# A change to a kernel

A Trainium2 kernel in Tile. Each change is traced through the code before it is run; then its result is given, and at the end why.

## The inputs

From the reference program:

~~~python
D_MODEL = 1024
BATCH = 1
SEQ = 256
DEPTH = 1
DEC_BATCH = 1
DEC_SEQ = 512
PAST_LEN = 128
RW = D_MODEL // 2
RN = 64
RH = RW // RN
DECAY_LORA = 64
AAA_LORA = 64
GATE_LORA = 160
GN_EPS = 64e-5
GW = D_MODEL - RW
GH = 4
GV = GW // GH
GK = GV // 2
GK_LORA = 16
GATE_NORM = 16.0
CHUNK = 64
GLA_EPS = 1e-5
R_COLS = 3 * RW + 2 * DECAY_LORA + 2 * AAA_LORA + GATE_LORA
G_COLS = 2 * GH * GK + GH * GV + GK_LORA + GH * GV
N_IN = R_COLS + G_COLS
N_MEM = 256
X_HEADS = 4
X_HD = D_MODEL // X_HEADS
D_FF = 4 * D_MODEL
NORM_EPS = 1e-6
kernel_name = 'hymba_rwkv7_gla_sandwich_encoder'
~~~

The reference program's inputs, by name, type and shape:

~~~text
x_prompt: float32 [1, 256, 1024]
x_sample: float32 [1, 512, 1024]
mem_prompt: float32 [1, 256, 1024]
mem_sample: float32 [1, 256, 1024]
g_mix_pre: float32 [1, 1024]
w_in: float32 [1, 1024, 3504]
mu_prev: float32 [1, 1952]
mu_next: float32 [1, 1952]
w0_f: float32 [1, 512]
w2_f: float32 [1, 64, 512]
w0_b: float32 [1, 512]
w2_b: float32 [1, 64, 512]
a0_f: float32 [1, 512]
a2_f: float32 [1, 64, 512]
a0_b: float32 [1, 512]
a2_b: float32 [1, 64, 512]
g2: float32 [1, 160, 512]
k_k: float32 [1, 512]
k_a: float32 [1, 512]
r_k: float32 [1, 8, 64]
lnx_w: float32 [1, 512]
lnx_b: float32 [1, 512]
gk2_f: float32 [1, 16, 256]
gkb_f: float32 [1, 256]
gk2_b: float32 [1, 16, 256]
gkb_b: float32 [1, 256]
gla_norm_w: float32 [1, 128]
w_out: float32 [1, 1024, 1024]
g_mix_post: float32 [1, 1024]
g_x_pre: float32 [1, 1024]
g_mem: float32 [1, 1024]
wq_x: float32 [1, 1024, 1024]
wkv_x: float32 [1, 1024, 2048]
wo_x: float32 [1, 1024, 1024]
g_x_post: float32 [1, 1024]
g_ffn_pre: float32 [1, 1024]
w_ff1: float32 [1, 1024, 4096]
w_ff2: float32 [1, 4096, 1024]
g_ffn_post: float32 [1, 1024]
~~~

## The kernel

This version passes the check below. Parts that the changes do not touch are left out, as marked.

~~~python
from contextlib import ExitStack
import concourse.bass as bass
import concourse.tile as tile
from concourse import mybir
from concourse.masks import make_identity
from concourse._compat import with_exitstack
F32 = mybir.dt.float32
F32R = mybir.dt.float32r
AF = mybir.ActivationFunctionType
ALU = mybir.AluOpType
PSUM = bass.MemoryType.PSUM
DRAM = bass.MemoryType.DRAM
PE = mybir.EngineType.PE
P = 128
D = 1024
KD = 8
T = 768
SEQS = ((0, 512), (512, 256))
NCH = 12
RW = 512
R_COLS = 1952
DFF = 4096
WBUFS = 3
X_SCALE = 256 ** -0.5
E_HALF = 0.6065306597126334
@with_exitstack
def kernel_body(ctx: ExitStack, tc: tile.TileContext, I, y_prompt, y_sample, stop=None, dbg=None):
# ... lines 28 to 30 left out
    pool = nc.gpsimd
    pe = nc.tensor
    dbg = dbg or {}
    def dma(out, in_):
        return nc.sync.dma_start(out=out, in_=in_)
    def order_after(ins, prev):
        if prev is not None:
            tc.add_manual_dep(
                ins.ins,
                prev.ins.name,
                mybir.DependencyInfo(mybir.DependencyClass.NoSync, mybir.DependencyReason.DATA),
                reason="psum group order",
            )
        return ins
    x_in = (I["x_sample"][0], I["x_prompt"][0])
    y_out = (y_sample[0], y_prompt[0])
    def x_rows(i):
        return x_in[0][i * P:(i + 1) * P, :] if i < 4 else x_in[1][(i - 4) * P:(i - 3) * P, :]
    def y_rows(i):
        return y_out[0][i * P:(i + 1) * P, :] if i < 4 else y_out[1][(i - 4) * P:(i - 3) * P, :]
    cp = ctx.enter_context(tc.tile_pool(name="cp", bufs=1))
    hp = ctx.enter_context(tc.tile_pool(name="hp", bufs=1))
    wp = ctx.enter_context(tc.tile_pool(name="wp", bufs=2))
    dp = ctx.enter_context(tc.tile_pool(name="dp", bufs=1, space=DRAM))
    ps = ctx.enter_context(tc.tile_pool(name="ps", bufs=1, space=PSUM))
    def psd(name):
        return ps.tile([P, 512], F32, tag="d", bufs=2, name=name)
    def psm(name):
        return ps.tile([P, 512], F32, tag="m", bufs=2, name=name)
    def psc(name):
        return ps.tile([P, 512], F32, tag="c", bufs=2, name=name)
    def psy(name):
        return ps.tile([P, 512], F32, tag="y", bufs=2, name=name)
    hT_hi = hp.tile([P, KD, T], F32R, tag="hh", name="hT_hi")
    hT_lo = hp.tile([P, KD, T], F32R, tag="hl", name="hT_lo")
    np1_cm = tc.tile_pool(name="np1", bufs=1)
    np1 = np1_cm.__enter__()
    xts = [np1.tile([P, D], F32, name=f"xt{i}") for i in range(6)]
    g_mix = np1.tile([P, D], F32, name="g_mix")
    for i, xt in enumerate(xts):
        dma(xt, x_rows(i))
        if i == 0:
            dma(g_mix, I["g_mix_pre"].broadcast_to([P, D]))
    ident = cp.tile([P, P], F32, name="ident")
    make_identity(nc, ident)
    ones_bd = cp.tile([P, P], F32, name="ones_bd")
# ... lines 77 to 79 left out
    ones_f = cp.tile([P, P], F32, name="ones_f")
    dve.memset(ones_f, 1.0)
    neg_half = cp.tile([P, 1], F32, name="neg_half")
    dve.memset(neg_half, -0.5)
    eps_kk = cp.tile([P, 1], F32, name="eps_kk")
    dve.memset(eps_kk, 1e-12)
    eps_gn = cp.tile([P, 1], F32, name="eps_gn")
    dve.memset(eps_gn, 64e-5)
    eps_gla = cp.tile([P, 1], F32, name="eps_gla")
    dve.memset(eps_gla, 1e-5)
    def tri_mask(name, cmp, step):
        m = cp.tile([P, 64], F32, name=name)
        pool.memset(m, 1.0)
        pool.affine_select(out=m[0:64, :], in_=m[0:64, :], compare_op=cmp, fill=0.0, base=0,
                           pattern=[[step, 64]], channel_multiplier=-step)
        dma(m[64:128, :], m[0:64, :])
        return m
    def bc(ap, n):
        return ap.unsqueeze(1).broadcast_to([ap.shape[0], n, ap.shape[1]])
    def fl(ap):
        return ap.rearrange("p a b -> p (a b)")
    def bl(ap, n):
        return ap.unsqueeze(2).broadcast_to([ap.shape[0], ap.shape[1], n])
    m_incl = (tri_mask("m_incl_f", ALU.is_ge, 1), tri_mask("m_incl_b", ALU.is_ge, -1))
    m_strict = (tri_mask("m_strict_f", ALU.is_gt, 1), tri_mask("m_strict_b", ALU.is_gt, -1))
    m_gla = cp.tile([P, 64], F32, name="m_gla")
    dma(m_gla[0:64, :], m_incl[0][0:64, :])
    dma(m_gla[64:128, :], m_incl[1][64:128, :])
    scan_mask = cp.tile([P, T], mybir.dt.bfloat16, name="scan_mask")
    dve.memset(scan_mask, 1.0)
    dve.memset(scan_mask[:, 0:T:64], 0.0)
    def split(hi, lo, src, lo_eng=None):
        act.activation(out=hi, in_=src, func=AF.Copy)
        (lo_eng or pool).tensor_tensor(out=lo, in0=src, in1=hi, op=ALU.subtract)
    nraw = [0]
    def load_split(src, hi, lo, lo_eng=None):
        for c0 in range(0, src.shape[-1], 512):
            cs = slice(c0, min(c0 + 512, src.shape[-1]))
            with tc.high_priority():
                raw = wp.tile([P, 512], F32, tag=("wr", "wh", "wl")[nraw[0] % 3], bufs=WBUFS, name="raw")[:, 0:cs.stop - c0]
                nraw[0] += 1
                dma(raw, src[:, cs])
                split(hi[:, cs], lo[:, cs], raw, lo_eng)
    def rstd_of(sp, src, eps, n, tag, junk=None):
        if junk is None:
            junk = sp.tile([P, n], F32, tag=tag + "j", bufs=1, name="junk")
        ss = sp.tile([P, 1], F32, tag=tag + "s", bufs=4, name="ss")
        act.activation(out=junk, in_=src, func=AF.Square, accum_out=ss)
        ms = sp.tile([P, 1], F32, tag=tag + "m", bufs=4, name="ms")
        pool.tensor_scalar(out=ms, in0=ss, scalar1=1.0 / n, scalar2=eps, op0=ALU.mult, op1=ALU.add)
        rs = sp.tile([P, 1], F32, tag=tag + "r", bufs=4, name="rs")
        pool.tensor_tensor(out=rs, in0=ms, in1=neg_half, op=ALU.pow)
        return rs
    def gain_row(sp, name, tag="grow"):
        g = sp.tile([P, D], F32, tag=tag, bufs=1, name="grow")
        dma(g, I[name].broadcast_to([P, D]))
        return g
    def pre_norm(sp, xt, tag, g, xn=None, junk=None):
        rs = rstd_of(sp, xt, 1e-6, D, tag, junk)
        if xn is None:
            xn = sp.tile([P, D], F32, tag=tag + "xn", bufs=2, name="xn")
        dve.scalar_tensor_tensor(out=xn, in0=xt, scalar=rs, in1=g, op0=ALU.mult, op1=ALU.mult)
        return xn
    def to_channels(xn, i, hi, lo, psf=psm):
        ts_ = slice(i * P, (i + 1) * P)
        for k0 in range(0, KD, 4):
            pt = psf("ptr")
            for k in range(4):
                pe.transpose(out=pt[:, k * P:(k + 1) * P], in_=xn[:, (k0 + k) * P:(k0 + k + 1) * P], identity=ident)
            pt = pt.rearrange("p (k x) -> p k x", k=4)
            act.activation(out=hi[:, k0:k0 + 4, ts_], in_=pt, func=AF.Copy)
            dve.tensor_tensor(out=lo[:, k0:k0 + 4, ts_], in0=pt, in1=hi[:, k0:k0 + 4, ts_], op=ALU.subtract)
    def load_block(parts, m, kd=KD, tag="w", kg=4, bufs=WBUFS, raw_bufs=WBUFS, pool_=None):
        sp = pool_ or wp
        res = []
        for k0 in range(0, kd, kg):
            with tc.high_priority():
                raw = sp.tile([P, kg, m], F32, tag=tag + "r", bufs=raw_bufs, name="wraw")
                for src, c0 in parts:
                    dma(raw[:, :, c0:c0 + src.shape[-1]], src[k0 * P:(k0 + kg) * P, :].rearrange("(k p) c -> p k c", p=P))
                hi = sp.tile([P, kg, m], F32R, tag=tag + "h", bufs=bufs, name="whi")
                lo = sp.tile([P, kg, m], F32R, tag=tag + "l", bufs=bufs, name="wlo")
                split(hi, lo, raw)
                res += [(hi[:, k, :], lo[:, k, :]) for k in range(kg)]
        return res
    def mm3(out, pairs):
        n = 3 * len(pairs)
        i = 0
        for (ah, al), (bh, bl) in pairs:
            for a, b in ((ah, bh), (ah, bl), (al, bh)):
                pe.matmul(out=out, lhsT=a, rhs=b, start=(i == 0), stop=(i == n - 1))
                i += 1
    def channels_product(w, m, hi, lo, seqs=SEQS, wc0=0):
        res = []
        for c0, n in seqs:
            pd = psd("pd")
            mm3(pd[0:m, 0:n], [((wh[:, wc0:wc0 + m], wl[:, wc0:wc0 + m]),
                                (hi[:, k, c0:c0 + n], lo[:, k, c0:c0 + n])) for k, (wh, wl) in enumerate(w)])
            res.append((c0, n, pd))
        return res
    for i, xt in enumerate(xts):
        to_channels(pre_norm(np1, xt, "n", g_mix), i, hT_hi, hT_lo)
    cv = cp.tile([P, P], F32, name="cv")
    mu0 = cp.tile([P, 16], F32, name="mu0")
    ka1 = cp.tile([P, 4], F32, name="ka1")
    rows = np1.tile([P, P], F32, name="rows")
# ... lines 186 to 188 left out
    def vec_rows(name, src, n):
        col[name] = nrow[0]
        dma(rows[nrow[0]:nrow[0] + n, :], src.rearrange("(b p) -> b p", p=P))
        nrow[0] += n
# ... lines 193 to 197 left out
        vec_rows(v, I[v][0], 4)
    vec_rows("r_k", I["r_k"][0].rearrange("h d -> (h d)"), 4)
    col["gkb"] = nrow[0]
    dma(rows[nrow[0]:nrow[0] + 4, 0:64], I["gkb_f"][0].rearrange("(h d) -> h d", d=64))
    dma(rows[nrow[0]:nrow[0] + 4, 64:128], I["gkb_b"][0].rearrange("(h d) -> h d", d=64))
    nrow[0] += 4
    vec_rows("gla_norm_w", I["gla_norm_w"][0], 1)
    assert nrow[0] <= P
    t = psm("cvp")
    pe.transpose(out=t[:, 0:P], in_=rows, identity=ident)
    dve.tensor_copy(out=cv, in_=t[:, 0:P])
    def cvc(name, i=0):
        return cv[:, col[name] + i:col[name] + i + 1]
    dve.tensor_tensor(out=mu0, in0=cv[:, col["mu_prev"]:col["mu_prev"] + 16],
                      in1=cv[:, col["mu_next"]:col["mu_next"] + 16], op=ALU.add)
    dve.tensor_scalar(out=mu0, in0=mu0, scalar1=-1.0, scalar2=1.0, op0=ALU.mult, op1=ALU.add)
    dve.tensor_scalar(out=ka1, in0=cv[:, col["k_a"]:col["k_a"] + 4], scalar1=-1.0, scalar2=1.0,
                      op0=ALU.mult, op1=ALU.add)
    np1_cm.__exit__(None, None, None)
    if "hT_hi" in dbg:
        dma(dbg["hT_hi"], hT_hi.bitcast(F32))
        dma(dbg["hT_lo"], hT_lo.bitcast(F32))
    if stop == "norm":
        return
    w_in = I["w_in"][0]
    lora = dp.tile([4, 5, P, T], F32, name="lora")
    gz = dp.tile([4, P, T], F32, name="gz")
    def w_cols(c0, n):
        return w_in[:, c0:c0 + n]
    def shift_evac(res, mu, dst, m=P):
        for c0, n, pd in res:
          with tc.high_priority():
            act.activation(out=dst(c0, n), in_=pd[0:m, 0:n], func=AF.Copy, scale=mu0[0:m, mu:mu + 1])
            o = dst(c0 + 1, n - 1)
            dve.scalar_tensor_tensor(out=o, in0=pd[0:m, 0:n - 1], scalar=cvc("mu_prev", mu)[0:m, :],
                                     in1=o, op0=ALU.mult, op1=ALU.add)
            o = dst(c0, n - 1)
            dve.scalar_tensor_tensor(out=o, in0=pd[0:m, 1:n], scalar=cvc("mu_next", mu)[0:m, :],
                                     in1=o, op0=ALU.mult, op1=ALU.add)
    with tc.tile_pool(name="lp", bufs=1) as lp:
        w2s = lp.tile([P, RW], F32, name="w2s")
        a2s = lp.tile([P, RW], F32, name="a2s")
        g2a = lp.tile([P, RW], F32, name="g2a")
        g2b = lp.tile([32, RW], F32, name="g2b")
        gk2s = lp.tile([48, 4, P], F32, name="gk2s")
        dma(w2s[0:64, :], I["w2_f"][0])
        dma(w2s[64:128, :], I["w2_b"][0])
        dma(a2s[0:64, :], I["a2_f"][0])
        dma(a2s[64:128, :], I["a2_b"][0])
        dma(g2a, I["g2"][0][0:128, :])
        dma(g2b, I["g2"][0][128:160, :])
        dma(gk2s[32:48, :, 0:64], I["gk2_f"][0].rearrange("r (h d) -> r h d", d=64))
        dma(gk2s[32:48, :, 64:128], I["gk2_b"][0].rearrange("r (h d) -> r h d", d=64))
        small = []
        for i, parts in enumerate((
            [(w_cols(1536, 128), 0)],
            [(w_cols(1664, 128), 0)],
            [(w_cols(1792, 128), 0)],
            [(w_cols(1920, 32), 0), (w_cols(2976, 16), 32)],
        )):
            m = 48 if i == 3 else P
            w = load_block(parts, m)
            st = lp.tile([m, T], F32, name=f"small{i}")
            shift_evac(channels_product(w, m, hT_hi, hT_lo), 12 + i,
                       lambda c0, n: st[:, c0:c0 + n], m)
            small.append(st)
        act.activation(out=small[0], in_=small[0], func=AF.Tanh)
        act.activation(out=small[2], in_=small[2], func=AF.Sigmoid)
        act.activation(out=small[3][0:32, :], in_=small[3][0:32, :], func=AF.Sigmoid)
        for p in range(4):
            cs = slice(p * P, (p + 1) * P)
            for kind in (0, 2):
                ots = [lp.tile([P, T], F32, tag="lo", bufs=6, name="lo_t") for _ in range(2)]
                wt, xt = (w2s, small[0]) if kind < 2 else (a2s, small[1])
                for c0, n in SEQS:
                    pts = [psm("lops"), psc("lops")]
                    for d, hs in enumerate((slice(0, 64), slice(64, 128))):
                        pe.matmul(out=pts[d][:, 0:n], lhsT=wt[hs, cs], rhs=xt[hs, c0:c0 + n], start=True, stop=True)
                    for d in range(2):
                        act.activation(out=ots[d][:, c0:c0 + n], in_=pts[d][:, 0:n], func=AF.Sigmoid,
                                       bias=cvc(("w0_f", "w0_b", "a0_f", "a0_b")[kind + d], p))
                for d in range(2):
                    dma(lora[p, kind + d], ots[d])
            ots = [lp.tile([P, T], F32, tag="lo", bufs=6, name="lo_t") for _ in range(2)]
            for c0, n in SEQS:
                pt, pz = psy("lops"), psd("gzps")
                pe.matmul(out=pt[:, 0:n], lhsT=g2a[:, cs], rhs=small[2][:, c0:c0 + n], start=True, stop=False)
                pe.matmul(out=pt[:, 0:n], lhsT=g2b[:, cs], rhs=small[3][0:32, c0:c0 + n], start=False, stop=True)
                pe.matmul(out=pz[:, 0:n], lhsT=gk2s[32:48, p, :], rhs=small[3][32:48, c0:c0 + n], start=True, stop=True)
                dve.tensor_copy(out=ots[0][:, c0:c0 + n], in_=pt[:, 0:n])
                dve.tensor_scalar(out=ots[1][:, c0:c0 + n], in0=pz[:, 0:n], scalar1=cvc("gkb", p), scalar2=None, op0=ALU.add)
            dma(lora[p, 4], ots[0])
            dma(gz[p], ots[1])
    if "lora" in dbg:
        dma(dbg["lora"], lora)
        dma(dbg["gz"], gz)
    if stop == "lora":
        return
    tc.keep_in_program_order(act.preload_act_table_set("natural_log_exp_and_others"))
    mixd = dp.tile([KD, P, T], F32, name="mixd")
    bond = dp.tile([4, P, T], F32, name="bond")
    ld = [dp.tile([32, 4, NCH, 32], F32, name=f"ld{d}") for d in range(2)]
    qd = [dp.tile([32, 4, NCH, 32], F32, name=f"qd{d}") for d in range(2)]
    td = [dp.tile([32, 4, NCH, 32], F32, name=f"td{d}") for d in range(2)]
    def slot(d, c):
        first, n = (0, 8) if c < 8 else (8, 4)
        i = (c - first) if d == 0 else (first + n - 1 - c)
        if i < 4:
            return 4 * i + (0 if c < 8 else 2) + d
        return 16 + 2 * (i - 4) + d
    def runs(chunks, d):
        out = []
        for c in chunks:
            s_ = slot(d, c)
            if out and out[-1][0] + len(out[-1][1]) == c and (
                    len(out[-1][1]) < 2 or s_ - out[-1][1][-1] == out[-1][1][1] - out[-1][1][0]):
                out[-1][1].append(s_)
            else:
                out.append((c, [s_]))
        res = []
        for c, sl in out:
            st = sl[1] - sl[0] if len(sl) > 1 else 1
            end = sl[-1] + (1 if st > 0 else -1)
            res.append((c, len(sl), slice(sl[0], None if end < 0 else end, st)))
        return res
    gqk = dp.tile([4, P, T], F32, name="gqk")
    ggd = dp.tile([4, P, T], F32, name="ggd")
    gvd = dp.tile([T, 512], F32, name="gvd")
    kvk = dp.tile([KD, P, 512], F32, name="kvk")
    kvv = dp.tile([4, P, D], F32, name="kvv")
    mems = (I["mem_sample"][0], I["mem_prompt"][0])
    wkv = I["wkv_x"][0]
    rkvd = dp.tile([2, 3, P, T], F32, name="rkvd")
    with tc.tile_pool(name="mp", bufs=1) as mp:
        ar, bkt, rbk, tts, tdz, px = [], [], [], [], [], []
        for d in range(2):
            ar.append(mp.tile([P, NCH, 3, 64], F32, name=f"ar{d}"))
            bkt.append(mp.tile([P, NCH, 2, 64], F32, name=f"bkt{d}"))
            rbk.append(mp.tile([P, NCH, P], F32, name=f"rbk{d}"))
            for i in range(2):
                t = mp.tile([P, NCH, 64], F32, name=f"tt{i}{d}")
                pool.memset(t, 0.0)
                tts.append(t)
            t = mp.tile([P, NCH, 32], F32, name=f"tdz{d}")
            pool.memset(t, 0.0)
            tdz.append(t)
            t = mp.tile([P, NCH, 65], F32, name=f"px{d}")
            pool.memset(t, 1.0)
            px.append(t)
        xv = mp.tile([P, 24, 2, 64], F32, name="xv")
        snf = mp.tile([P, 32, 32], F32, name="snf")
        sn = snf[0:112]
        sqf = mp.tile([P, 32, 32], F32, name="sqf")
        sq = sqf[0:112]
        sxf = mp.tile([P, 32, 32], F32, name="sxf")
        sx = sxf[0:112]
        stmp = mp.tile([112, 256], F32, name="stmp")
        pool.memset(sn, 0.0)
        def pt_(tag, shape=None, bufs=1):
            return mp.tile(shape or [P, T], F32, tag=tag, bufs=bufs, name=tag)
        def v3(ap, lo=0, hi=P):
            return ap[lo:hi, :].rearrange("p (c t) -> p c t", t=64)
        HS = (slice(0, 64), slice(64, 128))
        def rkv_block(p, i, dst):
            c0, mu = ((512, 4), (0, 0), (1024, 8))[i]
            w = load_block([(w_cols(c0 + p * P, P), 0)], P)
            shift_evac(channels_product(w, P, hT_hi, hT_lo), mu + p, dst)
        def rkv_early(p, i):
            ot = pt_("gd")
            rkv_block(p, i, lambda c, n: ot[:, c:c + n])
            dma(rkvd[p - 2, i], ot)
        def rkv(p):
            r_, k_ = pt_("r"), pt_("k")
            v_ = pt_("v", [P, T + 128])
            pool.memset(v_[:, 0:64], 0.0)
            pool.memset(v_[:, T + 64:T + 128], 0.0)
            for i, (t_, o) in enumerate(((k_, 0), (r_, 0), (v_, 64))):
                if p < 2:
                    rkv_block(p, i, lambda c, n: t_[:, o + c:o + c + n])
                else:
                    dma(t_[:, o:o + T], rkvd[p - 2, i])
            return dict(p=p, r=r_, k=k_, v=v_)
        def head_sums(src, fn):
            for c0, n in SEQS:
                pt = psm("hsum")
                pe.matmul(out=pt[:, 0:n], lhsT=ones_bd, rhs=src[:, c0:c0 + n], start=True, stop=True)
                fn(c0, n, pt)
        def decays(st, d):
# ... lines 386 to 405 left out
        def bk_of(pinv, nka, kd):
            b_ = mp.tile([P, NCH, 2, 64], F32, tag="bk", bufs=2, name="bk")
            dve.tensor_tensor(out=b_[0:64, :, 0, :], in0=v3(nka, 0, 64), in1=v3(pinv, 0, 64), op=ALU.mult)
            pool.tensor_tensor(out=b_[64:128, :, 1, :], in0=v3(nka, 64), in1=v3(pinv, 64), op=ALU.mult)
            dve.tensor_tensor(out=b_[0:64, :, 1, :], in0=v3(kd, 0, 64), in1=v3(pinv, 0, 64), op=ALU.mult)
            pool.tensor_tensor(out=b_[64:128, :, 0, :], in0=v3(kd, 64), in1=v3(pinv, 64), op=ALU.mult)
            return b_
        def lower(st, d):
            kkp, b_ = pt_("wa"), st["bk"][d]
            dve.tensor_tensor(out=v3(kkp), in0=v3(st["kk"]), in1=px[d][:, :, d:64 + d], op=ALU.mult)
            lt = mp.tile([P, NCH, 64], F32, tag="lsb", bufs=2, name="lsb")
            for c0, n in ((0, 8), (8, 4)):
                pm = psm("low").rearrange("p (c x) -> p c x", x=64)
                for c in range(n):
                    for h, hs in enumerate(HS):
                        pe.matmul(out=pm[hs, c, :], lhsT=b_[hs, c0 + c, h, :], rhs=v3(kkp, hs.start, hs.stop)[:, c0 + c, :],
                                  start=True, stop=True)
                act.activation(out=lt[:, c0:c0 + n, :], in_=pm[:, 0:n, :], func=AF.Copy)
            for j in range(4):
                dma(ld[d][:, j], lt[j * 32:(j + 1) * 32, :, (j % 2) * 32:(j % 2) * 32 + 32])
            st["lts"].append(lt)
        def prep(st):
            p = st["p"]
            kk, wa = pt_("kk"), pt_("wa")
            act.activation(out=wa, in_=st["k"], func=AF.Square, scale=cvc("k_k", p))
            dve.tensor_scalar(out=kk, in0=st["k"], scalar1=cvc("k_k", p), scalar2=None, op0=ALU.mult)
            head_sums(wa, lambda c0, n, pt: act.activation(out=wa[:, c0:c0 + n], in_=pt[:, 0:n], func=AF.Ln, bias=eps_kk))
            act.activation(out=wa, in_=wa, func=AF.Exp, scale=-0.5)
# ... lines 434 to 437 left out
            pcs = st["pcs"] = mp.tile([P, 24], F32, tag="pcs", bufs=2, name="pcs")
            for d in range(2):
# ... lines 440 to 444 left out
                for c, n, sl in runs(range(NCH), d):
                    pool.tensor_scalar(out=pcs[:, sl], in0=px[d][:, c:c + n, 64 if d == 0 else 0], scalar1=1.0, scalar2=None,
                                       op0=ALU.mult)
        def bonus(st):
            p, kds = st["p"], st["kds"]
            dve.scalar_tensor_tensor(out=kds, in0=kds, scalar=cvc("r_k", p), in1=st["r"], op0=ALU.mult, op1=ALU.mult)
            head_sums(kds, lambda c0, n, pt: dve.tensor_tensor(
                out=kds[:, c0:c0 + n], in0=pt[:, 0:n], in1=st["v"][:, 64 + c0:64 + c0 + n], op=ALU.mult))
            dma(bond[p], kds)
        GROUPS = ((0, 0), (1, 4), (0, 8), (1, 8), (0, 4), (1, 0))
        def ar_group(st, d, c):
            cs = slice(c, c + 4)
            ts_ = slice(c * 64, c * 64 + 256)
            kk, r_, a_ = st["kk"][:, ts_], st["r"][:, ts_], ar[d]
            dve.tensor_tensor(out=a_[0:64, cs, 0, :], in0=v3(kk, 0, 64), in1=px[d][0:64, cs, d:64 + d], op=ALU.mult)
            pool.tensor_tensor(out=a_[64:128, cs, 2, :], in0=v3(kk, 64), in1=px[d][64:128, cs, d:64 + d], op=ALU.mult)
            pool.tensor_tensor(out=a_[:, cs, 1, :], in0=v3(r_), in1=px[d][:, cs, 1 - d:65 - d], op=ALU.mult)
        def scores(b_, d, c):
            a_, cs = ar[d], slice(c, c + 4)
            sa = psc("sca").rearrange("p (u x) -> p u x", u=4)
            sb = psc("scb").rearrange("p (u x) -> p u x", u=4)
            for u in range(4):
                pe.matmul(out=sa[:, u, :], lhsT=fl(b_[0:64, c + u]), rhs=fl(a_[0:64, c + u, 0:2, :]),
                          start=True, stop=True)
                pe.matmul(out=sb[:, u, :], lhsT=fl(b_[64:128, c + u]), rhs=fl(a_[64:128, c + u, 1:3, :]),
                          start=True, stop=True)
            dve.tensor_tensor(out=a_[64:128, cs, 0, :], in0=sa[64:128, :, 0:64], in1=bc(m_strict[d][64:128, :], 4), op=ALU.mult)
            dve.tensor_tensor(out=rbk[d][:, cs, 0:64], in0=sa[:, :, 64:128], in1=bc(m_incl[d], 4), op=ALU.mult)
            dve.tensor_tensor(out=a_[0:64, cs, 2, :], in0=sb[0:64, :, 64:128], in1=bc(m_strict[d][0:64, :], 4), op=ALU.mult)
            dve.tensor_tensor(out=rbk[d][:, cs, 64:128], in0=sb[:, :, 0:64], in1=bc(m_incl[d], 4), op=ALU.mult)
            for h in range(2):
                pt = psc("bktp")[:, 0:256].rearrange("p (c x) -> p c x", c=4)
                for u in range(4):
                    pe.transpose(out=pt[:, u, :], in_=fl(b_[HS[h], c + u]), identity=ident[HS[h], HS[h]])
                act.activation(out=bkt[d][:, cs, h, :], in_=pt, func=AF.Copy)
        def inverses(st):
            flat = fl
            tt = st["tt"] = tts[st["p"] % 2::2]
            dma(sn[0:48], ld[0].rearrange("s b c t -> (b c) s t"))
# ... lines 484 to 500 left out
            for d in range(2):
                for j in range(4):
                    rs = slice(j * 32, j * 32 + 32)
                    dma(tt[d][rs, :, (j % 2) * 32:(j % 2) * 32 + 32], qd[d][:, j])
                    if j % 2 == d:
                        dma(tdz[d][rs], td[d][:, j])
        def join(st):
            tt, lts = st["tt"], st["lts"]
            fts = []
            for d in range(2):
                o1 = 32 - 32 * d
                pm = psc("merge1")[:, 0:NCH * 32].rearrange("p (c x) -> p c x", x=32)
                for c in range(NCH):
                    for hs in HS:
                        pe.matmul(out=pm[hs, c, :], lhsT=lts[d][hs, c, :], rhs=tdz[d][hs, c, :], start=True, stop=True)
                ft = sqf[:, 12 * d:12 * d + 12, :]
                for h in (0, 64):
                    act.activation(out=ft[h + o1:h + o1 + 32], in_=pm[h + o1:h + o1 + 32], func=AF.Copy)
                fts.append(ft)
            for d in range(2):
                o0, o1 = 32 * d, 32 - 32 * d
                pn = psc("merge2")[:, 0:NCH * 32].rearrange("p (c x) -> p c x", x=32)
                for c in range(NCH):
                    for h in (0, 64):
                        ks_ = slice(h + o1, h + o1 + 32)
                        pe.matmul(out=pn[h + o0:h + o0 + 32, c, :], lhsT=fts[d][ks_, c, :], rhs=tt[d][ks_, c, o1:o1 + 32],
                                  start=True, stop=True)
                for h in (0, 64):
                    dve.tensor_copy(out=tt[d][h + o0:h + o0 + 32, :, o1:o1 + 32], in_=pn[h + o0:h + o0 + 32])
        def products(st):
# ... lines 531 to 537 left out
            for w0 in range(0, 13, 4):
                nw = min(4, 13 - w0)
                pv = psc("pv").rearrange("p (w x) -> p w x", x=P)
                for w in range(w0, w0 + nw):
                    pe.transpose(out=pv[:, w - w0, :], in_=v_[:, w * 64:w * 64 + 128], identity=ident)
                for d in range(2):
                    for c, n, sl in runs([w for w in range(w0, w0 + nw) if w < NCH], d):
# ... lines 545 to 547 left out
        def recurrence(st):
            pcs, tt = st["pcs"], st["tt"]
            yb = st["yb"] = (psy("ys"), psy("yp"))
            last = [None, None]
            count = [0, 0]
            total = (2 * (8 * 2 * 2 - 2), 2 * (4 * 2 * 2 - 2))
            def ymm(seq, **kw):
                ins = pe.matmul(start=(count[seq] < 2), stop=(count[seq] >= total[seq] - 2), **kw)
                last[seq] = order_after(ins, last[seq])
                count[seq] += 1
            def evac(h, out, in_):
                if h == 0:
                    act.activation(out=out, in_=in_, func=AF.Copy)
                else:
                    dve.tensor_copy(out=out, in_=in_)
            for i in range(8):
# ... lines 564 to 567 left out
                rh = mp.tile([P, 4, 64], F32, tag="rh", bufs=1, name="rh")
                for h, hs in enumerate(HS):
                    pr = psc("rhs").rearrange("p (u x) -> p u x", x=64)
                    for u, (s_, d, c) in enumerate(units):
                        pe.matmul(out=pr[hs, u, :], lhsT=ar[d][:, c, 2 * h, :], rhs=xv[:, base + u, h, :], start=True, stop=True)
                    evac(h, rh[hs, 0:nu], pr[hs, 0:nu])
                sp_ = mp.tile([P, 4, 64], F32, tag="sp", bufs=1, name="sp")
                if i > 0:
                    for u, (s_, d, c) in enumerate(units):
                        for h, hs in enumerate(HS):
                            ymm(s_, out=yb[s_][hs, (c - 8 * s_) * 64:(c - 8 * s_) * 64 + 64], lhsT=xv[hs, base + u, h, :],
                                rhs=ar[d][hs, c, 1, :])
                    if nn:
                        for h, hs in enumerate(HS):
                            pool.tensor_tensor(out=sp_[hs, 0:nn], in0=xv[hs, base:base + nn, h, :],
                                               in1=bl(pcs[hs, base:base + nn], 64), op=ALU.mult)
                for h, hs in enumerate(HS):
                    pu = psc("u").rearrange("p (u x) -> p u x", x=64)
                    for u, (s_, d, c) in enumerate(units):
                        pe.matmul(out=pu[hs, u, :], lhsT=tt[d][hs, c, :], rhs=rh[hs, u, :], start=True, stop=True)
                    evac(h, xv[hs, base:base + nu, h, :], pu[hs, 0:nu])
                if nn:
                    pss = psc("s").rearrange("p (u x) -> p u x", x=64)
                    for u, (s_, d, c) in enumerate(units[0:nn]):
                        for h, hs in enumerate(HS):
                            pe.matmul(out=pss[hs, u, :], lhsT=bkt[d][:, c, h, :], rhs=xv[:, base + u, h, :],
                                      start=True, stop=True)
                    t1 = mp.tile([P, 4, 64], F32, tag="rh", bufs=1, name="t1")
                    dve.tensor_tensor(out=t1[:, 0:nn], in0=pss[:, 0:nn], in1=bl(pcs[:, base:base + nn], 64), op=ALU.mult)
                    for h, (hs, eng) in enumerate(zip(HS, (dve, pool))):
                        to = xv[hs, nb:nb + nn, h, :]
                        if i > 0:
                            eng.tensor_tensor(out=to, in0=t1[hs, 0:nn], in1=sp_[hs, 0:nn], op=ALU.add)
                        else:
                            eng.tensor_scalar(out=to, in0=t1[hs, 0:nn], scalar1=1.0, scalar2=None, op0=ALU.mult)
                for u, (s_, d, c) in enumerate(units):
                    for h in range(2):
                        ymm(s_, out=yb[s_][HS[h], (c - 8 * s_) * 64:(c - 8 * s_) * 64 + 64],
                            lhsT=xv[:, base + u, h, :], rhs=rbk[d][:, c, h * 64:h * 64 + 64])
        def finish(st):
            p, yb = st["p"], st["yb"]
            pa, pb = pt_("wc"), pt_("wb")
            for s_, (c0, n) in enumerate(SEQS):
                act.activation(out=pa[:, c0:c0 + n], in_=yb[s_][:, 0:n], func=AF.Copy)
            head_sums(pa, lambda c0, n, pt: dve.scalar_tensor_tensor(
# ... lines 613 to 626 left out
        def gla_dense(g, i):
# ... lines 628 to 630 left out
            for c, n, pd in channels_product(w, P, hT_hi, hT_lo):
                with tc.high_priority():
                    act.activation(out=ot[:, c:c + n], in_=pd[:, 0:n], func=AF.Copy)
            if g < 3:
# ... lines 635 to 637 left out
            for c, n in SEQS:
                pt = psd("gvt")
                for j in range(0, n, P):
                    pe.transpose(out=pt[:, j:j + P], in_=ot[:, c + j:c + j + P], identity=ident)
                with tc.high_priority():
                    dve.tensor_copy(out=vt[:, c:c + n], in_=pt[:, 0:n])
            dma(gvd.rearrange("(j p) e -> p j e", p=P)[:, :, i * P:(i + 1) * P], vt.rearrange("p (j e) -> p j e", e=P))
        def gla_head(h, slot_):
            odd = h % 2
            qs, ks, z = slot_(0), slot_(14 if odd else 1), slot_(15 if odd else 2)
            hr = slice((h % 2) * 64, (h % 2) * 64 + 64)
            for half in (slice(0, 64), slice(64, 128)):
                dma(qs[half], gqk[h // 2, hr])
                dma(ks[half], gqk[2 + h // 2, hr])
# ... lines 652 to 654 left out
            vd = slot_(8, 2).rearrange("p (c e) -> p c e", e=P)
            for half in (slice(0, 64), slice(64, 128)):
                dma(vd[half], gvd.rearrange("(c s) e -> s c e", s=64)[:, :, h * P:(h + 1) * P])
            e1, b16 = slot_(3), slot_(4)
# ... lines 659 to 670 left out
            dec = mp.tile([P, NCH], F32, tag="dec", bufs=2, name="dec")
            pool.tensor_scalar(out=dec[0:64], in0=g3(eb[0:64])[:, :, 63], scalar1=1.0, scalar2=None, op0=ALU.mult)
            pool.tensor_scalar(out=dec[64:128], in0=g3(eb[64:128])[:, :, 0], scalar1=1.0, scalar2=None, op0=ALU.mult)
            dve.tensor_tensor(out=ks, in0=ks, in1=ei, op=ALU.mult)
            dve.scalar_tensor_tensor(out=qs, in0=qs, scalar=0.125, in1=eb, op0=ALU.mult, op1=ALU.mult)
# ... lines 676 to 678 left out
            for c0, n in SEQS:
                pf, pb_ = psd("gsf"), psd("gsb")
                for c in range(0, n, 64):
                    cc = slice(c0 + c, c0 + c + 64)
                    pe.matmul(out=pf[0:64, c:c + 64], lhsT=ks[0:64, cc], rhs=qs[0:64, cc], start=True, stop=True)
                    pe.matmul(out=pb_[64:128, c:c + 64], lhsT=ks[64:128, cc], rhs=qs[64:128, cc], start=True, stop=True)
                dve.tensor_tensor(out=g3(at[0:64, c0:c0 + n]), in0=g3(pf[0:64, 0:n]), in1=bc(m_gla[0:64], n // 64), op=ALU.mult)
                dve.tensor_tensor(out=g3(at[64:128, c0:c0 + n]), in0=g3(pb_[64:128, 0:n]), in1=bc(m_gla[64:128], n // 64),
                                  op=ALU.mult)
            kt = slot_(5).rearrange("p (c e) -> p c e", e=P)
            for c0, n in SEQS:
                pt = psd("gkt")
                for j in range(0, n, P):
                    pe.transpose(out=pt[:, j:j + P], in_=kdec[:, c0 + j:c0 + j + P], identity=ident)
                act.activation(out=kt[:, c0 // P:(c0 + n) // P, :], in_=pt[:, 0:n].rearrange("p (j x) -> p j x", x=P), func=AF.Copy)
            sg = slot_(10, 2).rearrange("p (c e) -> p c e", e=P)
            pds = {}
            for c0 in range(0, NCH, 4):
                for par in range(2):
                    pt = psd("gds").rearrange("p (c e) -> p c e", e=P)
                    for c in (c0 + par, c0 + par + 2):
                        rs = slice(par * 64, par * 64 + 64)
                        pe.matmul(out=pt[:, (c - c0) // 2, :], lhsT=kt[rs, c // 2, :], rhs=vn[rs, c // 2, :], start=True, stop=True)
                        pds[c] = pt[:, (c - c0) // 2, :]
                    act.activation(out=sg[:, c0 + par:c0 + 4:2, :], in_=pt[:, 0:2, :], func=AF.Copy)
# ... lines 704 to 715 left out
            for c0, n in SEQS:
                po = psd("go")
                prev = None
                for c in range(0, n, 64):
                    cc = (c0 + c) // 64
                    tk = slice(c0 + c, c0 + c + 64)
                    prev = order_after(pe.matmul(out=po[:, c:c + 64], lhsT=st[:, cc, :], rhs=qs[:, tk],
                                                 start=(c == 0), stop=False), prev)
                    prev = order_after(pe.matmul(out=po[:, c:c + 64], lhsT=vd[:, cc, :], rhs=at[:, tk],
                                                 start=False, stop=(c == n - 64)), prev)
                act.activation(out=oa[:, c0:c0 + n], in_=po[:, 0:n], func=AF.Copy)
            act.activation(out=ob, in_=oa, func=AF.Square)
            for c0, n in SEQS:
                pt = psd("gsum")
                pe.matmul(out=pt[:, 0:n], lhsT=ones_f, rhs=ob[:, c0:c0 + n], start=True, stop=True)
                act.activation(out=ob[:, c0:c0 + n], in_=pt[:, 0:n], func=AF.Ln, bias=eps_gla, scale=1.0 / 128)
            act.activation(out=ob, in_=ob, func=AF.Exp, scale=-0.5)
# ... lines 733 to 742 left out
        def memory_blocks():
            mh = hp.tile([P, KD, 512], F32R, tag="hh", name="mem_hi")
            ml = hp.tile([P, KD, 512], F32R, tag="hl", name="mem_lo")
            g, *xts = (fl(t) for t in (sxf, snf, sqf))
            junk = mp.tile([P, D], F32, tag="bk", bufs=2, name="junk")
            dma(g, I["g_mem"].broadcast_to([P, D]))
            for i in range(4):
                xt = xts[i % 2]
                dma(xt, mems[i // 2][(i % 2) * P:(i % 2) * P + P, :])
                pre_norm(mp, xt, "mn", g, xt, junk)
                to_channels(xt, i, mh, ml, psd)
            for b in range(16):
                w = load_block([(wkv[:, b * P:(b + 1) * P], 0)], P)
                (_, _, pd), = channels_product(w, P, mh, ml, seqs=((0, 512),))
                if b >= KD:
                    ot = pt_("gd")
                    with tc.high_priority():
                        act.activation(out=ot[:, 0:512], in_=pd, func=AF.Copy)
                    pd = psd("kvt")
                    for j in range(4):
                        pe.transpose(out=pd[:, j * P:(j + 1) * P], in_=ot[:, j * P:(j + 1) * P], identity=ident)
                ot = pt_("r")[:, 0:512]
                with tc.high_priority():
                    act.activation(out=ot, in_=pd, func=AF.Copy)
                if b < KD:
# ... lines 768 to 775 left out
        def ahead(p):
            st = rkv(p)
            with tc.high_priority(offset=2000):
                prep(st)
                bonus(st)
                inverses(st)
            return st
        st, prev = ahead(0), None
        for f, i, j in early.pop(0):
            f(i, j)
        for p in range(npair):
            cur = st
            with tc.high_priority(offset=4000):
                products(cur)
                join(cur)
# ... lines 791 to 797 left out
            elif p == 2:
                ga = hp.tile([P, 8 * T], F32, tag="hh", name="gla_a")
                gb = hp.tile([P, 8 * T], F32, tag="hl", name="gla_b")
                for h in range(4):
                    gla_head(h, lambda i, n=1: (ga if i < 8 else gb)[:, (i % 8) * T:(i % 8 + n) * T])
            else:
                memory_blocks()
            with tc.high_priority(offset=4000):
                recurrence(cur)
            prev = cur
# ... lines 808 to 817 left out
    x1d = dp.tile([T, D], F32, name="x1d")
    x2d = dp.tile([T, D], F32, name="x2d")
    def load_half(sp, w, c0, kd=KD, kg=2, bufs=4):
        return load_block([(w[:, c0:c0 + 512], 0)], 512, kd=kd, tag="W", kg=kg, bufs=bufs, raw_bufs=2, pool_=sp)
    def tokens_product(w, hi, lo, i, kd=KD):
        pd = psd("pd")
        ts_ = slice(i * P, (i + 1) * P)
        mm3(pd, [((hi[:, k, ts_], lo[:, k, ts_]), w[k]) for k in range(kd)])
        return pd
    def post_norm(sp, mo, g, res, out):
        rs = rstd_of(sp, mo, 1e-6, D, "pn")
        dve.scalar_tensor_tensor(out=mo, in0=mo, scalar=rs, in1=g, op0=ALU.mult, op1=ALU.mult)
        dve.tensor_tensor(out=out, in0=mo, in1=res, op=ALU.add)
    def load_rows(sp, w, ks):
        res = {}
        for k in ks:
            hi = sp.tile([P, D], F32R, name=f"W_hi{k}")
            lo = sp.tile([P, D], F32R, name=f"W_lo{k}")
            load_split(w[k * P:(k + 1) * P, :], hi, lo)
            res[k] = (hi, lo)
        return res
    def out_projection(sp, wt, h, res_rows, g_post, xd, g_pre):
        g, gp = gain_row(sp, g_post), gain_row(sp, g_pre, "gpre")
        hh = hp.tile([P, KD, T], F32R, tag="hh", name="hT_hi")
        hl = hp.tile([P, KD, T], F32R, tag="hl", name="hT_lo")
        for i in range(6):
            ts_ = slice(i * P, (i + 1) * P)
            res = sp.tile([P, D], F32, tag="res", bufs=2, name="res")
            dma(res, res_rows(i))
            mo = sp.tile([P, D], F32, tag="mo", bufs=2, name="mo")
            ss = sp.tile([P, 2], F32, tag="ss2", bufs=2, name="ss2")
            pds = []
            for half in range(2):
                cs = slice(half * 512, half * 512 + 512)
                pd = (psd, psy)[i % 2]("po")
                mm3(pd, [((h[k][0][:, ts_], h[k][1][:, ts_]), (wt[k][0][:, cs], wt[k][1][:, cs])) for k in wt])
                with tc.high_priority():
                    act.activation(out=mo[:, cs], in_=pd, func=AF.Square, scale=1.0 / 32, accum_out=ss[:, half:half + 1])
                pds.append((pd, cs))
            with tc.high_priority():
                ms = sp.tile([P, 1], F32, tag="ms2", bufs=2, name="ms2")
                pool.tensor_scalar(out=ms, in0=ss[:, 0:1], scalar1=ss[:, 1:2], scalar2=1e-6, op0=ALU.add, op1=ALU.add)
                rs = sp.tile([P, 1], F32, tag="rs2", bufs=2, name="rs2")
                pool.tensor_tensor(out=rs, in0=ms, in1=neg_half, op=ALU.pow)
                for pd, cs in pds:
                    dve.scalar_tensor_tensor(out=mo[:, cs], in0=pd, scalar=rs, in1=g[:, cs], op0=ALU.mult, op1=ALU.mult)
                dve.tensor_tensor(out=res, in0=mo, in1=res, op=ALU.add)
                dma(xd[ts_, :], res)
                to_channels(pre_norm(sp, res, "pn", gp, mo, mo), i, hh, hl, (psm, psc)[i % 2])
        return hh, hl
    with tc.tile_pool(name="op1", bufs=1) as op1:
        order = (4, 5, 6, 7, 0, 1, 2, 3)
        mix = {}
        for k in order:
            mix[k] = tuple(op1.tile([P, T], F32R, name=f"mix_{n}{k}") for n in ("hi", "lo"))
            load_split(mixd[k], *mix[k], lo_eng=dve)
        hT_hi, hT_lo = out_projection(op1, load_rows(op1, I["w_out"][0], order), mix, x_rows, "g_mix_post", x1d,
                                      "g_x_pre")
# ... lines 876 to 880 left out
    with tc.tile_pool(name="ao", bufs=1) as ao:
        oh = ao.tile([P, KD, T], F32R, name="oh")
        ol = ao.tile([P, KD, T], F32R, name="ol")
        ap_cm = tc.tile_pool(name="ap", bufs=2)
        ap = ap_cm.__enter__()
        def queries(h):
            qh = ap.tile([P, 2, T], F32R, tag="qh", name="qh")
            ql = ap.tile([P, 2, T], F32R, tag="ql", name="ql")
            for b in range(2):
                w = load_block([(wq[:, (2 * h + b) * P:(2 * h + b + 1) * P], 0)], P)
                for c0, n, pd in channels_product(w, P, hT_hi, hT_lo):
                    with tc.high_priority():
                        act.activation(out=qh[:, b, c0:c0 + n], in_=pd[:, 0:n], func=AF.Copy)
                        dve.tensor_tensor(out=ql[:, b, c0:c0 + n], in0=pd[:, 0:n], in1=qh[:, b, c0:c0 + n], op=ALU.subtract)
            return qh, ql
        ahead_q = queries(0)
        wo = load_rows(ao, I["wo_x"][0], range(3))
        for h in range(4):
            (kh, kl), (vh, vl) = [[ap.tile([P] + sh, F32R, tag=t + x, bufs=1, name=t + x) for x in "hl"]
                                  for t, sh in (("k", [2, 512]), ("v", [4, 256]))]
            for i in range(4):
                raw = ap.tile([P, 512], F32, tag="kvr", bufs=2, name="kvr")
# ... lines 903 to 913 left out
            for s_, (c0, n) in enumerate(SEQS):
                ms = slice(s_ * 256, s_ * 256 + 256)
                pts = []
                for i in range(c0 // P, (c0 + n) // P):
# ... lines 918 to 920 left out
                    mx = ap.tile([P, 1], F32, tag="mx", bufs=4, name="mx")
                    dve.tensor_reduce(out=mx, in_=pm[:, 0:256], axis=mybir.AxisListType.X, op=ALU.max)
                    nm = ap.tile([P, 1], F32, tag="nm", bufs=4, name="nm")
                    pool.tensor_scalar(out=nm, in0=mx, scalar1=-X_SCALE, scalar2=None, op0=ALU.mult)
                    pr = ap.tile([P, 256], F32, tag="pr", bufs=6, name="pr")
                    sm = ap.tile([P, 1], F32, tag="sm", bufs=4, name="sm")
                    act.activation(out=pr, in_=pm[:, 0:256], func=AF.Exp, scale=X_SCALE, bias=nm, accum_out=sm)
                    rc = ap.tile([P, 1], F32, tag="rc", bufs=4, name="rc")
# ... lines 929 to 931 left out
                th = ap.tile([P, 2, 512], F32R, tag="th", bufs=1, name="th")
                tl = ap.tile([P, 2, 512], F32R, tag="tl", bufs=1, name="tl")
# ... lines 934 to 948 left out
        with tc.tile_pool(name="op2", bufs=1) as op2:
# ... lines 950 to 956 left out
    with tc.tile_pool(name="fp", bufs=1) as fp:
        acc = fp.tile([P, 6, D], F32, name="acc")
        g = gain_row(fp, "g_ffn_post")
        for f in range(8):
            uh = fp.tile([P, 4, T], F32R, tag="uh", bufs=2, name="uh")
            ul = fp.tile([P, 4, T], F32R, tag="ul", bufs=2, name="ul")
            for b in range(4):
                w = load_block([(I["w_ff1"][0][:, (4 * f + b) * P:(4 * f + b + 1) * P], 0)], P)
                for c0, n, pd in channels_product(w, P, hT_hi, hT_lo):
                    rl = fp.tile([P, 512], F32, tag="rl", bufs=2, name="rl")
# ... lines 967 to 971 left out
            for half, i in ((h, i) for h in range(2) for i in range(6)) if f < 7 else ((h, i) for i in range(6) for h in range(2)):
                if f == 7 and not half:
                    res = fp.tile([P, D], F32, tag="res", bufs=2, name="res")
# ... lines 975 to 984 left out
_INS = [
# ... lines 986 to 990 left out
_OUTS = [(1, 256, 1024), (1, 512, 1024)]
def kernel(**inputs):
# ... lines 993 to 997 left out
    for name in _INS:
        a = np.ascontiguousarray(inputs[name])
        arrays[f"in_{name}_dram"] = a
        aps[name] = nc.dram_tensor(f"in_{name}_dram", a.shape, mybir.dt.from_np(a.dtype), kind="ExternalInput").ap()
    outs = [nc.dram_tensor(f"out_{i}_dram", shape, F32, kind="ExternalOutput").ap() for i, shape in enumerate(_OUTS)]
# ... lines 1003 to 1007 left out
~~~

## The check

Each version is built for the chip and then run in the instruction-level simulator with its race detector on. The run must end, and the outputs must be finite and agree with the reference within bounds. A version can fail by a data race, a semaphore race, a deadlock, NaN or inf, wrong values, a read of memory that it has not written, or a refusal by the build. The simulator fills memory that was never written with NaN and refuses most reads of bytes that still belong to an earlier tile. Tile gives a tile its slot at its first write; tiles of one tag take their slots in the order in which the code first writes them, while other ready work may be reordered; a deadlock over slots is found when the kernel is built. The race detector takes semaphore waits and drains, with what follows from them, as order. Queue order serves between TensorE's matmuls and transposes, except in the row-tile case below; on another engine it does not order a compute instruction's write after an earlier compute instruction's read, whatever the distance. It also counts as data races, when nothing orders them, two engines on one PSUM bank and 32-partition quadrant, reads included; two matmuls from different row tiles of one tiling mode into one bank and quadrant; and two Pool instructions in which different Q7 cores both read or both write the same 16 partitions, the cores being counted from each operand's start partition. A wait on an engine's compute instruction covers its earlier compute instructions. Most reads of SBUF or PSUM bytes last written under another tensor's name are refused, padding included.

## Change 1, to the kernel above

~~~diff
--- before.py
+++ after.py
@@ -240,6 +240,7 @@
         g2a = lp.tile([P, RW], F32, name="g2a")
         g2b = lp.tile([32, RW], F32, name="g2b")
         gk2s = lp.tile([48, 4, P], F32, name="gk2s")
+        pool.memset(gk2s, 0.0)
         dma(w2s[0:64, :], I["w2_f"][0])
         dma(w2s[64:128, :], I["w2_b"][0])
         dma(a2s[0:64, :], I["a2_f"][0])
@@ -248,6 +249,14 @@
         dma(g2b, I["g2"][0][128:160, :])
         dma(gk2s[32:48, :, 0:64], I["gk2_f"][0].rearrange("r (h d) -> r h d", d=64))
         dma(gk2s[32:48, :, 64:128], I["gk2_b"][0].rearrange("r (h d) -> r h d", d=64))
+        def halves(name, t, lo_eng=None):
+            hi = lp.tile(list(t.shape), F32R, name=f"{name}_hi")
+            lo = lp.tile(list(t.shape), F32R, name=f"{name}_lo")
+            with tc.high_priority():
+                split(hi, lo, t, lo_eng)
+            return hi, lo
+        w2s, a2s, g2a, g2b = (halves(n, t) for n, t in (("w2s", w2s), ("a2s", a2s), ("g2a", g2a), ("g2b", g2b)))
+        gk2s = [t.rearrange("r (h d) -> r h d", d=P) for t in halves("gk2s", fl(gk2s))]
         small = []
         for i, parts in enumerate((
             [(w_cols(1536, 128), 0)],
@@ -264,6 +273,7 @@
         act.activation(out=small[0], in_=small[0], func=AF.Tanh)
         act.activation(out=small[2], in_=small[2], func=AF.Sigmoid)
         act.activation(out=small[3][0:32, :], in_=small[3][0:32, :], func=AF.Sigmoid)
+        small = [halves(f"small{i}", t, dve) for i, t in enumerate(small)]
         for p in range(4):
             cs = slice(p * P, (p + 1) * P)
             for kind in (0, 2):
@@ -272,7 +282,7 @@
                 for c0, n in SEQS:
                     pts = [psm("lops"), psc("lops")]
                     for d, hs in enumerate((slice(0, 64), slice(64, 128))):
-                        pe.matmul(out=pts[d][:, 0:n], lhsT=wt[hs, cs], rhs=xt[hs, c0:c0 + n], start=True, stop=True)
+                        mm3(pts[d][:, 0:n], [([w[hs, cs] for w in wt], [x[hs, c0:c0 + n] for x in xt])])
                     for d in range(2):
                         act.activation(out=ots[d][:, c0:c0 + n], in_=pts[d][:, 0:n], func=AF.Sigmoid,
                                        bias=cvc(("w0_f", "w0_b", "a0_f", "a0_b")[kind + d], p))
@@ -281,9 +291,10 @@
             ots = [lp.tile([P, T], F32, tag="lo", bufs=6, name="lo_t") for _ in range(2)]
             for c0, n in SEQS:
                 pt, pz = psy("lops"), psd("gzps")
-                pe.matmul(out=pt[:, 0:n], lhsT=g2a[:, cs], rhs=small[2][:, c0:c0 + n], start=True, stop=False)
-                pe.matmul(out=pt[:, 0:n], lhsT=g2b[:, cs], rhs=small[3][0:32, c0:c0 + n], start=False, stop=True)
-                pe.matmul(out=pz[:, 0:n], lhsT=gk2s[32:48, p, :], rhs=small[3][32:48, c0:c0 + n], start=True, stop=True)
+                tk = slice(c0, c0 + n)
+                mm3(pt[:, 0:n], [([w[:, cs] for w in g2a], [x[:, tk] for x in small[2]]),
+                                 ([w[:, cs] for w in g2b], [x[0:32, tk] for x in small[3]])])
+                mm3(pz[:, 0:n], [([w[32:48, p, :] for w in gk2s], [x[32:48, tk] for x in small[3]])])
                 dve.tensor_copy(out=ots[0][:, c0:c0 + n], in_=pt[:, 0:n])
                 dve.tensor_scalar(out=ots[1][:, c0:c0 + n], in0=pz[:, 0:n], scalar1=cvc("gkb", p), scalar2=None, op0=ALU.add)
             dma(lora[p, 4], ots[0])
~~~

### Trace

1. The diff by hunk.
 - Hunk 1: `pool.memset(gk2s, 0.0)` on the [48, 4, 128] tile, before its two DMAs.
 - Hunk 2: `halves` allocates `{name}_hi` and `{name}_lo` in `lp` as F32R and calls `split` under high priority. It is applied to `w2s`, `a2s`, `g2a`, `g2b` and to `fl(gk2s)`; the gk2s halves are viewed again as [48, 4, 128].
 - Hunk 3: `small` becomes four hi/lo pairs, with the subtract on `dve`.
 - Hunk 4: the `lops` matmuls for w and a go through `mm3`, in banks of tags m and c.
 - Hunk 5: the g product (tag y) and the gk product (tag d) go through `mm3`.

2. Hunk 1, who writes what. Before the change only rows 32:48 of `gk2s` were written, by two DMAs: columns 0:64 and 64:128 of each of the 4 heads, so all 512 floats of those 16 rows. The new split reads rows 0:48. Are rows 0:32 unwritten? The memset covers 48 partitions by 512 floats under the same tile, so rows 0:32 hold 0.0. The DMAs overwrite rows 32:48. The write-after-write is Pool against a DMA on one tile, and Tile tracks it and sets the wait. The split then depends on both the memset and the DMAs. Closed by `pool.memset(gk2s, 0.0)`.

3. Do the other sources have holes? `w2s` and `a2s` get rows 0:64 and 64:128 from two DMAs each, 512 columns. `g2a` gets 128 rows, and `g2b` is [32, 512] and gets rows 128:160 of `g2`, which is 32 rows. Every element is written before `halves` reads it, as the halves are traced after the DMAs.

4. Python names in hunk 2. The tuple `(("w2s", w2s), ...)` is the outermost iterable of the generator, so it is evaluated with the old tiles before the names are rebound. Each result is a (hi, lo) tuple, and unpacking four into four names fits. `fl(gk2s)` gives [48, 512], so `t.shape` gives [48, 512]; the halves are [48, 512], and `"r (h d) -> r h d"` with d=128 gives h=4. The index `w[32:48, p, :]` for p=0..3 is in range and yields [16, 128].

5. Slots. Do the `hi` and `lo` tiles share one slot because of the variable name, with `bufs=1`? That would deadlock, as five pairs live together. `load_rows` makes tiles the same way, variable `hi`, `name=f"W_hi{k}"`, `bufs=1`, and keeps eight in use at once; so the given name separates them. The new names `w2s_hi` to `gk2s_lo` and `small0_hi` to `small3_lo` are all different, and none equals `small0` to `small3`. Eighteen tiles, each with a slot of its own, cannot wait on one another.

6. Space. New in `lp`: five pairs of 2 KiB halves = 20 KiB, and four pairs of 3 KiB = 24 KiB. Old in `lp`: 5 x 2 + 4 x 3 + 6 x 3 = 40 KiB. `lp` is therefore 84 KiB. `hp` holds 2 x 24 = 48 KiB. `wp` holds tags wr, wh and wl, 3 x 3 x 2 = 18 KiB. `cp` is some 5 KiB from the printed tiles. That is about 155 KiB, and `np1` is closed. The Trainium skill, on the SBUF page, puts the usable size near 208 KiB per partition. The margin is some 50 KiB, and `mp` opens only after `lp` closes.

7. Engine legality of the splits. `act.activation(out=hi, in_=src, func=AF.Copy)` writes F32R in SBUF; the subtract runs on Pool (weights) or DVE (small), all operands in SBUF. Both DVE inputs start at partition 0, so no two inputs lie in different quadrants. On Pool, output and inputs of every split start at partition 0, as does the memset, so core k handles partitions 16k to 16k+15 throughout; Pool instructions do not meet on one partition from different cores.

8. Hunk 3, read order. `small[0]`, `small[2]` and rows 0:32 of `small[3]` are activated in place before `halves`; `small[3]` rows 32:48 keep the raw gk values. `shift_evac` with m=48 writes all 48 rows over columns 0:512 and 512:768. The split takes `small[3]` over 48 rows, all written. Does high priority lift the split above the Tanh? Priority chooses among ready work, and the read-after-write on `small[0]` remains as a dependency. The comprehension's `i` and `t` are local. No stale value is taken.

9. Hunk 4, first trip: p=0, kind=0, c0=0, n=512. `pts` is one m bank and one c bank. For d=0, `mm3` gets one pair, n=3 matmuls: hi·hi with start, hi·lo, lo·hi with stop. K is rows 0:64, M is 128, N is 512: one bank. For d=1 rows are 64:128 in the c bank. The two row tiles thus never write one bank in the same round. Last trip, p=3, kind=2, c0=512, n=256: the slice is 512:768, output [:, 0:256]. `wt` is then the `a2s` pair and `xt` the `small[1]` pair, each of length 2, as `(ah, al), (bh, bl)` wants.

10. Reuse of those banks. A later `psm` tile reuses the slot only after the Sigmoid read of the earlier one, so a matmul from another row tile comes after an ACT read that waited on the former matmul. Within one `mm3`, all three matmuls share a row tile, and TensorE keeps program order. The start flag clears the bank's bits once, at the first of the three, and no second group is open in that bank.

11. Hunk 5. `mm3(pt[:, 0:n], ...)` has two pairs, n=6: i=0 starts, i=5 stops. Matmuls 0..2 have K=128 (`g2a` with `small[2]`), 3..5 have K=32 (`g2b` with rows 0:32 of `small[3]`). Is this a row-tile conflict in one y bank? The check names different row tiles of one tiling mode; a full-height tile and a 32-row tile are of different modes, and the K=32 one starts at row 0. They are in queue order on TensorE. Closed by the operand start rows.

12. `pz`: K=16 at rows 32:48 on both operands, M=128, three matmuls in a separate d bank, one row tile. Start partition 32 is a legal tile row. Does F32R forbid a short K at row 32? The Trainium skill states of float32r only that col_grp is forced to 0xf, and the outputs here already span 128 PSUM partitions from 0; about rows it does not say. A refusal there remains possible but has no printed support.

13. F32R rounding. Both operands of every new matmul are tiles that ACT, Pool or DVE wrote as F32R, none a reinterpreted F32 view; mixed F32 by F32R operands do not occur. Numerically, hi + lo keeps the rounding remainder, and only lo·lo is dropped. The values feed Sigmoids and a bias add, so the deviation is small.

14. Evacuation lines are unchanged: Sigmoid reads `pts[d][:, 0:n]`, `tensor_copy` reads `pt`, `tensor_scalar` reads `pz`, each a fully written region. No removed line carried a wait of its own; Tile sets all of them.

15. Forecast. No fault was followed to a failure. The riskiest new access is the split over all 48 rows of `gk2s`, where rows 0:32 had no writer; `pool.memset(gk2s, 0.0)` closes it. What remains is a possible build rule on F32R with K=16 at row 32. A pass is expected.

Verdict before the run: it passes the check (chance of passing: 86 in 100).

### Result

The version passed the check.

## Why change 1 passed

A near version deadlocked:

~~~text
DeadlockException: Deadlock detected!
Tile gla_b_5279 (needed by I-5368, InstMemset from kernel.py::717) is waiting for a slot of tag 'hl' of pool 'hp' (bufs=1); all of that tag's slots are held by hT_lo_70.
Tile lp_hi_318 (needed by I-320, InstActivation from kernel.py::112) is waiting for a slot of tag 'lp_hi' (without tag= or offset=, a tile's tag is its name) of pool 'lp' (bufs=1); all of that tag's slots are held by lp_hi_314.
Tile whi_1071 (needed by I-1073, InstActivation from kernel.py::112) is waiting for a slot of tag 'wh' of pool 'wp' (bufs=3); all of that tag's slots are held by whi_1003, whi_1065, whi_997.
[cut]
~~~

From that version to this one:

~~~diff
--- before.py
+++ after.py
@@ -250,12 +250,12 @@
         dma(gk2s[32:48, :, 0:64], I["gk2_f"][0].rearrange("r (h d) -> r h d", d=64))
         dma(gk2s[32:48, :, 64:128], I["gk2_b"][0].rearrange("r (h d) -> r h d", d=64))
-        def halves(t, lo_eng=None):
-            hi = lp.tile(list(t.shape), F32R, name="lp_hi")
-            lo = lp.tile(list(t.shape), F32R, name="lp_lo")
+        def halves(name, t, lo_eng=None):
+            hi = lp.tile(list(t.shape), F32R, name=f"{name}_hi")
+            lo = lp.tile(list(t.shape), F32R, name=f"{name}_lo")
             with tc.high_priority():
                 split(hi, lo, t, lo_eng)
             return hi, lo
-        w2s, a2s, g2a, g2b = (halves(t) for t in (w2s, a2s, g2a, g2b))
-        gk2s = [t.rearrange("r (h d) -> r h d", d=P) for t in halves(fl(gk2s))]
+        w2s, a2s, g2a, g2b = (halves(n, t) for n, t in (("w2s", w2s), ("a2s", a2s), ("g2a", g2a), ("g2b", g2b)))
+        gk2s = [t.rearrange("r (h d) -> r h d", d=P) for t in halves("gk2s", fl(gk2s))]
         small = []
         for i, parts in enumerate((
@@ -274,5 +274,5 @@
         act.activation(out=small[2], in_=small[2], func=AF.Sigmoid)
         act.activation(out=small[3][0:32, :], in_=small[3][0:32, :], func=AF.Sigmoid)
-        small = [halves(t, dve) for t in small]
+        small = [halves(f"small{i}", t, dve) for i, t in enumerate(small)]
         for p in range(4):
             cs = slice(p * P, (p + 1) * P)
~~~

The riskiest place is the slot bookkeeping in `halves`. One helper makes nine `hi` tiles and nine `lo` tiles in `lp`, a pool with `bufs=1`. All five weight pairs must stay live until the matmuls in the `p` loop. Those matmuls also need the `small` pairs, which are written later.

What keeps this right is `name=f"{name}_hi"` and `name=f"{name}_lo"`, fed by `"w2s"`, `"a2s"`, `"g2a"`, `"g2b"`, `"gk2s"` and `f"small{i}"`. Each tile then has a tag and a slot of its own.

The near version wrote `name="lp_hi"`. The message states the deciding rule: "without tag= or offset=, a tile's tag is its name". It shows `lp_hi_318` waiting while `lp_hi_314` holds the only slot. By call order these are the `a2s` and `w2s` halves. Freeing the `w2s` half needs its matmuls, which read the split `small[0]`. That split is the sixth tile of the same tag, and tiles of one tag are first written in code order, so the wait closes on itself. The waits on `wh` and `hl` are likely consequences of it.

Rows 0:32 of `gk2s`, which the split newly reads, are covered by `pool.memset(gk2s, 0.0)`.

The trace in hindsight. The forecast was right. Step 5 decided it: it asked whether the `hi` and `lo` tiles share one slot and closed that on the given names, using `load_rows` as evidence. The message confirms it.

The space sum recounts correctly: 40 + 44 = 84 KiB for `lp`, about 155 KiB in all.

Step 12 is false in "states of float32r only that col_grp is forced to 0xf": the DMA page also says a float32r source is read as float32 and a float32r destination always casts. Its open doubt, F32R with K=16 at row 32, is settled for the build and the simulator; no chip run is shown. Step 13 is incomplete in "The values feed Sigmoids and a bias add": the g product in `pt` goes through neither, as `dve.tensor_copy` only copies it to `ots[0]`. No step rested on left-out lines.

To carry over. When a helper allocates tiles in a `bufs=1` pool and is called several times, check that each tile that must stay live together gets a distinct name or tag, or that their shared tag is given enough `bufs=`, since without `tag=` or `offset=` the name is the tag.
